# A change to a kernel

A Trainium2 kernel in Tile for eight cores. Each change is traced through the code before it is run; then its result is given, and at the end why.

## The inputs

From the reference program:

~~~python
D_MODEL = 1024
BATCH = 1
SEQ = 1024
DEPTH = 1
GRID_W = 64
CTX_LEN = 256
EPS = 1e-6
RG_WIDTH = D_MODEL
RG_BLOCKS = 16
RG_BLOCK = RG_WIDTH // RG_BLOCKS
RG_C = 8.0
CONV_W = 4
CONV_PAD_LEFT = 2
ML_WIDTH = D_MODEL
ML_HEADS = 4
ML_HEAD_DIM = ML_WIDTH // ML_HEADS
ML_QKV_BLOCK = 4
ML_CHUNK = 64
N_IN = 2 * RG_WIDTH + 2 * ML_WIDTH + 2 * D_MODEL
D_FF = int(math.ceil(8 * D_MODEL / 3 / 256)) * 256
kernel_name = "hybrid_rglru_mlstm_dit_block"
~~~

The reference program's inputs, by name, type and shape, before any split over the cores:

~~~text
x: bfloat16 [1, 1024, 1024]
c: bfloat16 [1, 1024]
ctx: bfloat16 [1, 256, 1024]
c_ctx: bfloat16 [1024]
w_mod: bfloat16 [1, 1024, 6144]
b_mod: bfloat16 [1, 6144]
norm1_g: bfloat16 [1, 1024]
norm2_g: bfloat16 [1, 1024]
w_in: bfloat16 [1, 1024, 6144]
rg_conv_w: bfloat16 [1, 4, 1024]
rg_conv_b: bfloat16 [1, 1024]
rg_wa: bfloat16 [1, 2, 16, 64, 64]
rg_ba: bfloat16 [1, 2, 1024]
rg_wx: bfloat16 [1, 2, 16, 64, 64]
rg_bx: bfloat16 [1, 2, 1024]
rg_lambda: bfloat16 [1, 2, 1024]
ml_conv_w: bfloat16 [1, 4, 1024]
ml_conv_b: bfloat16 [1, 1024]
ml_wq: bfloat16 [1, 256, 4, 4]
ml_wk: bfloat16 [1, 256, 4, 4]
ml_wv: bfloat16 [1, 256, 4, 4]
ml_wi: bfloat16 [1, 2, 3072, 4]
ml_bi: bfloat16 [1, 2, 4]
ml_wf: bfloat16 [1, 2, 3072, 4]
ml_bf: bfloat16 [1, 2, 4]
ml_norm_g: bfloat16 [1, 1024]
ml_skip: bfloat16 [1, 1024]
w_branch_rg: bfloat16 [1, 1024, 1024]
w_branch_ml: bfloat16 [1, 1024, 1024]
w_out: bfloat16 [1, 1024, 1024]
w_ffn_in: bfloat16 [1, 1024, 5632]
w_ffn_out: bfloat16 [1, 2816, 1024]
final_norm_g: bfloat16 [1024]
~~~

## The kernel

This version passes the check below. Parts that the changes do not touch are left out, as marked.

~~~python
from contextlib import ExitStack
import ml_dtypes
import numpy as np
import concourse.bass as bass
import concourse.tile as tile
from concourse import mybir
BF = mybir.dt.bfloat16
F32 = mybir.dt.float32
FR = mybir.dt.float32r
AF = mybir.ActivationFunctionType
ALU = mybir.AluOpType
AX = mybir.AxisListType
# ... lines 13 to 18 left out
NJ = 11
# ... lines 20 to 44 left out
        before = p[:, None] < p[None, :]
# ... lines 46 to 56 left out
def kernel(tc, ins, outs):
    nc = tc.nc
    V, S, P, T, Y = nc.vector, nc.scalar, nc.gpsimd, nc.tensor, nc.sync
    pid = nc.partition_id()
    d = pid % 2
    par = (pid // 2) * 2 + (1 - d)
# ... lines 63 to 68 left out
    with es:
        ps = es.enter_context(tc.psum_pool(name="ps", bufs=8))
        K = es.enter_context(tc.sbuf_pool(name="keep", bufs=1))
        es.enter_context(tc.manual_schedule(engines={ET.PE, ET.Activation, ET.DVE, ET.Pool}))
        A = es.enter_context(tc.sbuf_pool(name="arena", bufs=1))
        def bank(dt=F32, shape=None):
            return ps.tile(shape or [128, 512], dt, name="bank", tag="bank")
        def at(kb, shape, dt, name, bufs=None):
            return A.tile(shape, dt, name=name, offset=int(kb * 1024), bufs=bufs)
        def exchange(dst, src, stream, **pat):
            with tc.collective(replica_groups=GROUP, shared_outs=[dst], sems=1, stream=stream) as cc:
                (r,) = cc.sems
                inc = cc.remote_dma_broadcast_einops(dst, src, remote_sem=r, **pat)
                cc.wait_inc(r, inc, acquire=[dst])
        hp = pid // 2
        cst = K.tile([128, 288], BF, name="cst")
        S.dma_start(out=cst[:], in_=t_cs[:, :])
# ... lines 86 to 89 left out
        V.memset(va2[:], 0.0)
        vb = K.tile([128, 128], BF, name="vb")
        V.memset(vb[:], 0.0)
        rgw = at(41, [128, 2, 2, 128], BF, "rgw")
# ... lines 94 to 100 stand in the diff
        S.dma_start(out=va[0:8, :], in_=ins["c"][0].rearrange("(k p) -> k p", p=128))
        S.dma_start(out=va[8:16, :], in_=ins["c_ctx"][:].rearrange("(k p) -> k p", p=128))
        dum = K.tile([128, 1], F32, name="dum")
        S.activation(dum[:], epsf[:], AF.Silu)
# ... lines 105 to 112 stand in the diff
        Y.dma_start(out=va[16:18, :], in_=ins["b_mod"][0, bass.ds(pid * 256, 256)].rearrange("(k p) -> k p", p=128))
        Y.dma_start(out=va[18:26, :], in_=ins["norm1_g"][0].rearrange("(k p) -> k p", p=128))
        xa = at(0, [128, 10, 1024], BF, "xa")
        win = ins["w_in"][0].rearrange("(k p) n -> p k n", p=128)
        w1 = at(28, [128, 8, 256], BF, "w1")
        identf = K.tile([128, 128], F32, name="identf")
        for s in range(10):
            if s == 2:
                Y.dma_start(out=identf[:], in_=t_ci[:, :])
            if s == 4:
                Y.dma_start(out=w1[:], in_=win[:, :, bass.ds(hp * 256 + 2048, 256)])
            Y.dma_start(out=xa[:, s, :], in_=xv[8 * s : 8 * s + 8, :, :] if s < 8 else ins["ctx"][0, 128 * (s - 8) : 128 * (s - 7), :])
        w1r = at(156.25, [128, 8, 128], BF, "w1r")
        Y.dma_start(out=w1r[:], in_=win[:, :, bass.ds(pid * 128, 128)])
        Y.dma_start(out=vb[19:21, :], in_=ins["rg_lambda"][0])
        for b in range(2):
            Y.dma_start(out=vb[4 + 4 * b : 8 + 4 * b, :], in_=ins["ml_conv_w"][0, :, bass.ds(hp * 256 + b * 128, 128)])
        Y.dma_start(out=vb[13:15, :], in_=ins["ml_conv_b"][0, bass.ds(hp * 256, 256)].rearrange("(b n) -> b n", b=2))
        Y.dma_start(out=vb[0:4, :], in_=ins["rg_conv_w"][0])
        Y.dma_start(out=vb[12:13, :], in_=ins["rg_conv_b"][:, :])
        Y.dma_start(out=vb[15:17, :], in_=ins["rg_ba"][0])
        Y.dma_start(out=vb[17:19, :], in_=ins["rg_bx"][0])
        Y.dma_start(out=vb[21:22, :], in_=ins["ml_norm_g"][:, :])
        Y.dma_start(out=vb[22:23, :], in_=ins["ml_skip"][:, :])
        w4 = K.tile([128, 3, 2, 4], BF, name="w4")
        for q, nm in enumerate(("ml_wq", "ml_wk", "ml_wv")):
            Y.dma_start(out=w4[:, q], in_=ins[nm][0, bass.ds(hp * 64, 64)].rearrange("(b n) i o -> (n i) b o", b=2))
        wgt = K.tile([128, 2, 2, 3, 2, 4], BF, name="wgt")
        for g, nm in enumerate(("ml_wi", "ml_wf")):
            for q in range(2):
                for b in range(2):
                    Y.dma_start(
                        out=wgt[:, g, q, :, b],
                        in_=ins[nm][0, q].rearrange("(q r) h -> r q h", q=3)[bass.ds(hp * 256 + 128 * b, 128)],
                    )
        for g, nm in enumerate(("rg_wa", "rg_wx")):
            for b in range(2):
                Y.dma_start(
                    out=rgw[b * 64 : b * 64 + 64, :, g, b * 64 : b * 64 + 64],
                    in_=ins[nm][0, :, b].rearrange("d i o -> i d o"),
                )
        gbias = K.tile([128, 2], BF, name="gbias")
        Y.dma_start(out=gbias[:, 0:1], in_=ins["ml_bi"][0, 0, :].partition_broadcast(128))
        Y.dma_start(out=gbias[:, 1:2], in_=ins["ml_bf"][0, 0, :].partition_broadcast(128))
        dcf = at(44, [128, 366], F32, "dcf")
        Y.dma_start(out=dcf[:], in_=t_cf[bass.ds(d * 128, 128), :])
        dcb = at(46, [128, 1024], BF, "dcb")
        Y.dma_start(out=dcb[:], in_=t_cb[bass.ds(d * 128, 128), :])
# ... lines 161 to 171 stand in the diff
        P.memset(z8[:], 0.0)
        for t in (ub[:, 0], ub[:, 1], rb[:]):
            P.tensor_copy(t[:, 0:2], z8[:, 0:2])
            P.tensor_copy(t[:, 1026:1029], z8[:, 0:3])
            P.tensor_copy(t[:, 1285:1288], z8[:, 0:3])
        pv = bank(BF, [128, 128])
        T.transpose(pv[:], va[:], identb)
        junk = at(173.25, [128, 1024], BF, "junk")
        V.scalar_tensor_tensor(junk[:], x_t[:], 1.0, x_t[:], op0=ALU.mult, op1=ALU.mult, accum_out=ss[:, 0:1])
        vA = K.tile([128, 128], F32, name="vA")
# ... lines 182 to 192 stand in the diff
            for j in range(nj):
                for k in range(8):
                    T.matmul(pm[:, 2 * j : 2 * j + 2], wt[:, k, j * 128 : (j + 1) * 128], sil[:, k, :], start=(k == 0), stop=(k == 7))
            V.tensor_tensor(
                dst.rearrange("p (j c) -> p j c", c=2),
                pm[:, 0 : 2 * nj].rearrange("p (j c) -> p j c", c=2),
                vA[:, brow : brow + nj].unsqueeze(2).to_broadcast([128, nj, 2]),
                op=ALU.add,
            )
        gat32 = at(48, [128, 8, 1280], FR, "gat32")
        gat = at(88, [128, 8, 1280], BF, "gat")
        def xtile(s):
            pt = bank(BF, [128, 8, 128])
            for k in range(8):
# ... lines 207 to 214 stand in the diff
        V.tensor_copy(mvt[:], mall[:, :, 0:4])
        mv = mvt[:].rearrange("p r (i c) -> p (r i) c", c=2)
        g1n, g2n, gfn = vA[:, 18:26], vA[:, 36:44], vA[:, 44:52]
        s1 = K.tile([128, 8, 2], F32, name="s1")
        for c in range(2):
            V.scalar_tensor_tensor(s1[:, :, c], mv[:, 8:16, c], 1.0, g1n, op0=ALU.add, op1=ALU.mult)
        shb = K.tile([128, 8, 2], BF, name="shb")
# ... lines 222 to 242 stand in the diff
                T.matmul(pb[:, 2 * b : 2 * b + 2], w1[:, k, b * 128 : b * 128 + 128], shb[:, k, :], start=(k == 0), stop=(k == 7))
        bias = K.tile([128, 3, 2], F32, name="bias")
# ... lines 245 to 252 stand in the diff
            V.tensor_tensor(t[:, 0:n], o[:, 0:n], rsb[:, 512 * hh : 512 * hh + n], op=ALU.mult)
            return t[:, 0:n]
        def proj(b, hh):
            n = 256 if hh == 2 else 512
            o = bank()
            for k in range(8):
                w = wl[:, k, b * 128 : b * 128 + 128] if hh < 2 else wc[:, k, b * 128 : b * 128 + 128] if b < 2 else wcr[:, k, :]
                T.matmul(o[:, 0:n], w, gat32[:, k, 512 * hh : 512 * hh + n], start=(k == 0), stop=(k == 7))
            t = evac(o, hh)
            bi = bias[:, b, (1 if hh == 2 else 0) : (2 if hh == 2 else 1)]
            if hh == 2:
                dst = ub[:, b, 1029:1285] if b < 2 else rb[:, 1029:1285]
                S.activation(dst, t, AF.Identity, bias=bi)
            elif b < 2:
                S.activation(ub[:, b, 2 + 512 * hh : 2 + 512 * hh + 512], t, AF.Identity, bias=bi)
            else:
# ... lines 269 to 299 stand in the diff
            for b in range(2):
                V.tensor_tensor(
                    bdn[:, q, b],
                    w4[:, q, b, :].unsqueeze(1).to_broadcast([128, 32, 4]),
                    bmask.unsqueeze(2).to_broadcast([128, 32, 4]),
# ... lines 305 to 319 stand in the diff
            if len(sent) > 1:
                tc.add_manual_dep(
                    t.ins, sent[-2].ins.name, mybir.DependencyInfo(mybir.DependencyClass.Sync, mybir.DependencyReason.DATA), reason="at most two bulk pieces in flight"
                )
            sent.append(t)
        def mat(kb, nm, name):
            t = at(kb, [128, 8, 1024], BF, name)
            for h in range(4):
                bulk(t[:, 2 * h : 2 * h + 2], ins[nm][0].rearrange("(k p) n -> p k n", p=128)[:, 2 * h : 2 * h + 2])
            return t
        fsrc = ins["w_ffn_in"][0].rearrange("(k p) n -> p k n", p=128)
# ... lines 331 to 339 left out
        def ffn_out(j):
            n = 4 if j < 5 else 2
            t = at(gofs[j], [128, n, 1024], BF, f"wfo{j}")
            for a in range(0, n, 2):
                r0 = 512 * j + 128 * a
                bulk(t[:, a : a + 2, :], ins["w_ffn_out"][0, r0 : r0 + 256, :].rearrange("(a p) n -> p a n", p=128))
# ... lines 346 to 348 left out
        def conv(buf, i, seg):
            o = bank()
            base, n = (1027, 256) if seg == 2 else (512 * seg, 512)
            for j in range(4):
# ... lines 353 to 398 stand in the diff
                u0 = 1029 + 128 * c if c < 2 else 2 + 128 * (c - 2)
                for b in range(2):
# ... lines 401 to 450 stand in the diff
        ta = [big[:, 4, :], big[:, 5, :]]
        aa = [big[:, 6, :], big[:, 7, :]]
        hdd = ta
        def rg_tanh(dd):
            for g in range(2):
                for p0, n in ((0, 256), (256, 512), (768, 512)):
                    o = bank()
                    T.matmul(o[:, 0:n], rgw[:, dd, g, :], xrb[:, p0 : p0 + n], start=True, stop=True)
                    S.activation((thr, thi)[g][dd][:, p0 : p0 + n], o[:, 0:n], AF.Tanh, scale=0.5, bias=hb[:, 2 * g + dd : 2 * g + dd + 1])
        qt = at(161.25, [128, 2, 1024], FR, "qt")
        vx = at(173.25, [128, 10, 257], BF, "vx")
        P.memset(vx[:, :, 256:257], 1.0)
        xs = at(130.5, [128, 1024], BF, "xs")
        P.tensor_scalar(xs[:], xcb[:].rearrange("p b t -> p (b t)")[:, bass.ds(d * 1280 + 256, 1024)], ngh[:, 1:2], None, op0=ALU.mult)
        kw = at(178.4375, [128, 10, 256], BF, "kw")
        def do_qt(b, hh):
            o = bank()
            T.matmul(o[:], mqk[:, b, :], xc[:, b, 256 + 512 * hh : 768 + 512 * hh], start=True, stop=True)
            V.tensor_copy(qt[:, b, 512 * hh : 512 * hh + 512], o[:])
        def do_vx(cc):
            o = bank()
            for c2 in range(2):
                c = 2 * cc + c2
                u0 = 1029 + 128 * c if c < 2 else 2 + 128 * (c - 2)
                for b in range(2):
                    T.matmul(o[:, c2 * 256 + b * 128 : c2 * 256 + b * 128 + 128], ub[:, b, u0 : u0 + 128], bdv[:, b, :], start=True, stop=True)
            V.tensor_copy(vx[:, 2 * cc : 2 * cc + 2, 0:256], o[:].rearrange("p (c n) -> p c n", c=2))
            o = bank(BF, [128, 2, 2, 128])
            for c2 in range(2):
                c = 2 * cc + c2
# ... lines 481 to 490 stand in the diff
            o = bank()
            for k in range(8):
                T.matmul(o[:], w2s[:, k, b, :], gat[:, k, 512 * hh : 512 * hh + 512], start=(k == 0), stop=(k == 7))
            S.activation(
                bun[:, 4 * hh : 4 * hh + 4, SLOT[b], :],
                o[:].rearrange("p (s t) -> p s t", s=4),
                AF.Tanh if b else AF.Gelu_apprx_tanh,
# ... lines 498 to 508 stand in the diff
        fx = K.tile([128, 10], F32, name="fx")
# ... lines 510 to 543 stand in the diff
            o = bank()
            T.matmul(o[:, 0 : n * 128], identb, dcb[:, 0 : n * 128], start=True, stop=False)
            for c in range(g0, g1):
                T.matmul(
# ... lines 548 to 555 stand in the diff
        V.tensor_tensor(mx[:], pbm, Mend[:].unsqueeze(1).to_broadcast([128, 10, 10]), op=ALU.add)
        Mp = K.tile([128, 10], F32, name="Mp")
        V.tensor_reduce(Mp[:], mx[:], axis=AX.X, op=ALU.max)
# ... lines 559 to 565 left out
        D = K.tile([128, 4, 10], F32, name="D")
        V.tensor_tensor(D[:, 1], Gc[:], Mi[:], op=ALU.subtract)
        V.tensor_tensor(D[:, 0], Mp[:], Mt[:], op=ALU.subtract)
# ... lines 569 to 576 stand in the diff
        PT = W
        for hh in range(2):
            o = bank()
            T.matmul(o[:], identb, dcb[:, 512:1024], start=True, stop=False)
            for n in range(4):
                c = 2 + 4 * hh + n
                T.matmul(o[:, n * 128 : (n + 1) * 128], nMt[:, c : c + 1].to_broadcast([128, 128]), identf[:], start=False, stop=(n == 3))
            for n in range(4):
                c = 2 + 4 * hh + n
                S.activation(W[:, 4 * hh + n, :], o[:, n * 128 : (n + 1) * 128], AF.Exp, bias=Gc[:, c : c + 1])
            sc = bank()
            for n in range(4):
                c = 4 * hh + n
                for b in range(2):
                    T.matmul(
                        sc[:, n * 128 : (n + 1) * 128],
                        xc[:, b, 256 + c * 128 : 256 + (c + 1) * 128],
# ... lines 594 to 598 left out
            o = bank()
            for n in range(4):
                T.matmul(o[:, n * 128 : (n + 1) * 128], D[:, 0, 2 + 4 * hh + n : 3 + 4 * hh + n].to_broadcast([128, 128]), identf[:], start=True, stop=True)
# ... lines 602 to 608 stand in the diff
        vxf = vx[:].rearrange("p c n -> p (c n)")
        PTf = PT[:].rearrange("p c n -> p (c n)")
        def rg2(dd):
            V.scalar_tensor_tensor(thr[dd], thr[dd], 1.0, ta[dd], op0=ALU.add, op1=ALU.mult)
            S.activation(ta[dd], thr[dd], AF.Sqrt, scale=0.25)
            P.tensor_tensor(thi[dd], thi[dd], ta[dd], op=ALU.mult)
        def rg3(dd):
            hd, a_, b_ = hdd[dd], aa[dd], thi[dd]
            if dd == 0:
                V.tensor_tensor_scan(hd, a_, b_, 0.0, op0=ALU.mult, op1=ALU.add)
            else:
# ... lines 620 to 631 stand in the diff
            Cp, Cn = Cs[(i + 1) % 2], Cs[i % 2]
            if i < 9:
                for b in range(2):
                    o = bank()
                    T.matmul(o[:, 0:257], kwf[:, bass.ds(n * 256 + b * 128, 128)], vxf[:, bass.ds(n * 257, 257)], start=True, stop=True)
                    if i == 0:
                        V.tensor_copy(Cn[:, b, :], o[:, 0:257])
                    else:
                        V.scalar_tensor_tensor(Cn[:, b, :], Cp[:, b, :], D[:, 3, bass.ds(n, 1)], o[:, 0:257], op0=ALU.mult, op1=ALU.add)
            if i >= 2:
                m = n - 2
                oi = bank()
                T.matmul(oi[:, 0:257], PTf[:, bass.ds(m * 128, 128)], vxf[:, bass.ds(n * 257, 257)], start=True, stop=False)
                for b in range(2):
                    T.matmul(oi[:, 0:257], qtb[:, b, bass.ds(m * 128, 128)], Cp[:, b, :], start=False, stop=(b == 1))
                dn = K.tile([128, 1], F32, name="dn", bufs=2)
                V.scalar_tensor_tensor(dn[:], oi[:, 256:257], -1.0, D[:, 2, bass.ds(n, 1)], op0=ALU.mult, op1=ALU.max)
                V.tensor_tensor(dn[:], dn[:], oi[:, 256:257], op=ALU.max)
                V.reciprocal(dn[:], dn[:])
                S.activation(hO[:, bass.ds(m * 256, 256)], oi[:, 0:256], AF.Copy, scale=dn[:])
            if i in extra:
                extra[i]()
        for j in range(3):
# ... lines 655 to 660 stand in the diff
        V.tensor_tensor(
            bun[:, :, 4, :].rearrange("p s (c r) -> p s c r", r=16),
            hdd[0][:, 256:1280].rearrange("p (r s c) -> p s c r", s=8, c=8),
# ... lines 664 to 666 left out
        V.scalar_tensor_tensor(
            bun[:, :, 1, :], bun[:, :, 0, :], 1.0, xs[:].rearrange("p (s t) -> p s t", s=8), op0=ALU.add, op1=ALU.mult
        )
        V.tensor_scalar(bun[:, :, 0, :], bun[:, :, 0, :], 1.0, ngh[:, 0:1], op0=ALU.add, op1=ALU.mult)
        bal = at(183.5, [128, 8, 5, 128], BF, "bal")
        exchange(bal[:].rearrange("p r a t -> p r (a t)"), bun[:].rearrange("p s a t -> p s (a t)"), "bundle", rearrange="R p S f -> S p R f")
        for j in range(3, 10):
            ffn_in(j)
        mvB = mallB[:].rearrange("p r (i c) -> p (r i) c", c=2)
        s2 = K.tile([128, 8], F32, name="s2")
        V.scalar_tensor_tensor(s2[:], mvB[:, 16:24, 0], 1.0, g2n, op0=ALU.add, op1=ALU.mult)
        gate1h = K.tile([128, 8], F32, name="gate1h")
        V.tensor_scalar(gate1h[:], mvB[:, 0:8, 0], 0.5, None, op0=ALU.mult)
        sh2, gate2 = mvB[:, 8:16, 0], mvB[:, 24:32, 0]
        px = bank(BF, [128, 8, 128])
        xT = at(181.5, [128, 8, 128], BF, "xT")
# ... lines 683 to 703 stand in the diff
                mm = 4 * h + m
                T.transpose(o[:, m, :], hn[:, mm // 2, (mm % 2) * 128 : (mm % 2) * 128 + 128], identb)
            V.tensor_tensor(yml[:, 4 * h : 4 * h + 4, :], o[:], bal[:, 4 * h : 4 * h + 4, 0, :], op=ALU.mult)
            V.tensor_tensor(yml[:, 4 * h : 4 * h + 4, :], yml[:, 4 * h : 4 * h + 4, :], bal[:, 4 * h : 4 * h + 4, 1, :], op=ALU.add)
        mix = at(136.0, [128, 8, 128], BF, "mix")
        mrg = at(138.0, [128, 8, 128], F32, "mrg")
        for h in range(2):
# ... lines 711 to 715 left out
            V.scalar_tensor_tensor(mrg[:, 4 * h : 4 * h + 4, :], bal[:, 4 * h : 4 * h + 4, 2, :], 1.0, o[:].rearrange("p (m t) -> p m t", m=4), op0=ALU.add, op1=ALU.mult)
        ffn_in(10)
        ffn_out(0)
        for h in range(2):
            o = bank()
            for m in range(4):
# ... lines 722 to 734 stand in the diff
                h, m = divmod(mm, 4)
                if m == 0:
                    o = bank()
                for k in range(8):
                    T.matmul(o[:, m * 128 : (m + 1) * 128], wo[:, k, mm * 128 : (mm + 1) * 128], mix[:, k, :], start=(k == 0), stop=(k == 7))
                V.scalar_tensor_tensor(x1[:, mm, :], o[:, m * 128 : (m + 1) * 128], gate1h[:, mm : mm + 1], xT[:, mm, :], op0=ALU.mult, op1=ALU.add)
                S.activation(sqb[:, mm, :], x1[:, mm, :], AF.Square)
            if mm > 0:
# ... lines 743 to 758 stand in the diff
                for a in range(2):
# ... lines 760 to 773 stand in the diff
        for mm in range(9):
            if mm < 8:
                h, m = divmod(mm, 4)
                if m == 0:
                    o = bank()
                for j in range(2 * NJ):
                    T.matmul(o[:, m * 128 : (m + 1) * 128], wfo[j // 4][:, j % 4, mm * 128 : (mm + 1) * 128], act[:, j, :], start=(j == 0), stop=(j == 2 * NJ - 1))
                V.scalar_tensor_tensor(x2[:, mm, :], o[:, m * 128 : (m + 1) * 128], gate2[:, mm : mm + 1], x1[:, mm, :], op0=ALU.mult, op1=ALU.add)
                S.activation(sqb[:, mm, :], x2[:, mm, :], AF.Square)
                V.tensor_scalar(xg[:, mm, :], x2[:, mm, :], gfn[:, mm : mm + 1], None, op0=ALU.mult)
# ... lines 784 to 793 stand in the diff
        exchange(oall[:], fin[:], "out", repeat="R p f -> S p R f")
        ov = outs[0][0].rearrange("(r c) e -> c r e", c=64)
        for s in range(8):
            (Y if s % 2 == 0 else S).dma_start(out=ov[8 * s : 8 * s + 8, :, :], in_=oall[:, s, :])
~~~

## The check

Each version is built for the chip and then run in the instruction-level simulator with its race detector on. The run must end, and the outputs must be finite and agree with the reference within bounds. A version can fail by a data race, a semaphore race, a deadlock, NaN or inf, wrong values, a read of memory that it has not written, or a refusal by the build. The simulator fills memory that was never written with NaN and refuses most reads of bytes that still belong to an earlier tile. Tile gives a tile its slot at its first write; tiles of one tag take their slots in the order in which the code first writes them, while other ready work may be reordered; a deadlock over slots is found when the kernel is built. The race detector takes semaphore waits and drains, with what follows from them, as order. Queue order serves between TensorE's matmuls and transposes, except in the row-tile case below; on another engine it does not order a compute instruction's write after an earlier compute instruction's read, whatever the distance. It also counts as data races, when nothing orders them, two engines on one PSUM bank and 32-partition quadrant, reads included; two matmuls from different row tiles of one tiling mode into one bank and quadrant; and two Pool instructions in which different Q7 cores both read or both write the same 16 partitions, the cores being counted from each operand's start partition. A wait on an engine's compute instruction covers its earlier compute instructions. Most reads of SBUF or PSUM bytes last written under another tensor's name are refused, padding included.

## Change 1, to the kernel above

~~~diff
--- before.py
+++ after.py
@@ -94,7 +94,7 @@
         V.memset(rgw[:], 0.0)
         epsf = K.tile([128, 1], F32, name="epsf")
         V.memset(epsf[:], EPS)
-        ss = K.tile([128, 2], F32, name="ss")
+        ss = K.tile([128, 3], F32, name="ss")
         V.memset(ss[:], 1.0)
         onesf = K.tile([128, 128], F32, name="onesf")
         V.memset(onesf[:], 1.0)
@@ -105,8 +105,6 @@
         x_t = K.tile([128, 1024], BF, name="x_t")
         xv = ins["x"][0].rearrange("(r c) e -> c r e", c=64)
         Y.dma_start(out=x_t[:], in_=xv[bass.ds(pid * 8, 8), :, :])
-        cx_t = at(22, [32, 1024], BF, "cx_t")
-        Y.dma_start(out=cx_t[:], in_=ins["ctx"][0, bass.ds(pid * 32, 32), :])
         wmA = at(24, [128, 8, 256], BF, "wmA")
         wmv = ins["w_mod"][0].rearrange("(k p) n -> p k n", p=128)
         Y.dma_start(out=wmA[:], in_=wmv[:, :, bass.ds(pid * 256, 256)])
@@ -161,11 +159,6 @@
         Y.dma_start(out=va2[0:4, :], in_=ins["b_mod"][0, bass.ds(pid * 512 + 2048, 512)].rearrange("(k p) -> k p", p=128))
         Y.dma_start(out=va2[4:12, :], in_=ins["norm2_g"][0].rearrange("(k p) -> k p", p=128))
         Y.dma_start(out=va2[12:20, :], in_=ins["final_norm_g"][:].rearrange("(k p) -> k p", p=128))
-        wmB = at(161.25, [128, 8, 512], BF, "wmB")
-        Y.dma_start(out=wmB[:], in_=wmv[:, :, bass.ds(pid * 512 + 2048, 512)])
-        w2 = at(108, [128, 8, 4, 128], BF, "w2")
-        for b, base in enumerate((1024, 3072, 4096, 5120)):
-            Y.dma_start(out=w2[:, :, b, :], in_=win[:, :, bass.ds(pid * 128 + base, 128)])
         ub = at(136, [128, 2, 1288], FR, "ub")
         rb = at(188.5, [128, 1288], BF, "rb")
         z8 = K.tile([128, 8], F32, name="z8")
@@ -182,11 +175,9 @@
         V.tensor_copy(vA[:, 0:26], pv[:, 0:26])
         sil = K.tile([128, 8, 2], BF, name="sil")
         S.activation(sil[:].rearrange("p k c -> p c k"), vA[:, 0:16].rearrange("p (c k) -> p c k", c=2), AF.Silu)
-        junk2 = at(175.25, [32, 1024], BF, "junk2")
-        V.scalar_tensor_tensor(junk2[:], cx_t[:], 1.0, cx_t[:], op0=ALU.mult, op1=ALU.mult, accum_out=ss[0:32, 1:2])
-        mmine = K.tile([128, 6], F32, name="mmine")
-        rs = mmine[:, 4:6]
-        S.activation(rs, ss[:], AF.Sqrt, scale=1.0 / 1024, bias=epsf[:])
+        mmine = K.tile([128, 5], F32, name="mmine")
+        rs = mmine[:, 4:5]
+        S.activation(rs, ss[:, 0:1], AF.Sqrt, scale=1.0 / 1024, bias=epsf[:])
         V.reciprocal(rs, rs)
         def mods(wt, nj, dst, brow):
             pm = bank()
@@ -207,8 +198,13 @@
                 T.transpose(pt[:, k, :], xa[:, s, k * 128 : k * 128 + 128], identb)
             (V.tensor_copy if s % 2 else S.copy)(gat32[:, :, 128 * s : 128 * s + 128], pt[:])
         mods(wmA, 2, mmine[:, 0:4], 16)
-        mall = K.tile([128, 8, 6], F32, name="mall")
+        mall = K.tile([128, 8, 5], F32, name="mall")
         exchange(mall[:], mmine[:], "mods", repeat="R p f -> S p R f")
+        wmB = at(161.25, [128, 8, 512], BF, "wmB")
+        P.dma_start(out=wmB[:], in_=wmv[:, :, bass.ds(pid * 512 + 2048, 512)])
+        w2 = at(108, [128, 8, 4, 128], BF, "w2")
+        for b, base in enumerate((1024, 3072, 4096, 5120)):
+            P.dma_start(out=w2[:, :, b, :], in_=win[:, :, bass.ds(pid * 128 + base, 128)])
         for s in range(6):
             xtile(s)
         mvt = K.tile([128, 8, 4], F32, name="mvt")
@@ -222,21 +218,18 @@
         wl = at(116, [128, 8, 384], FR, "wl")
         wc = at(128, [128, 8, 256], FR, "wc")
         wcr = at(169.25, [128, 8, 128], FR, "wcr")
+        V.tensor_copy(shb[:], mv[:, 0:8, :])
         for k in range(8):
-            V.tensor_scalar(wl[:, k, 0:256], w1[:, k], s1[:, k, 0:1], None, op0=ALU.mult)
-        V.tensor_copy(shb[:], mv[:, 0:8, :])
+            if k in (2, 5, 7):
+                S.activation(wl[:, k, 0:256], w1[:, k], AF.Copy, scale=s1[:, k, 0:1])
+            else:
+                V.tensor_scalar(wl[:, k, 0:256], w1[:, k], s1[:, k, 0:1], None, op0=ALU.mult)
         rsb = at(183.5, [128, 1280], F32, "rsb")
         for h in range(2):
             o = bank()
             for r_ in range(4):
                 T.matmul(o[:, r_ * 128 : (r_ + 1) * 128], mall[:, 4 * h + r_, 4:5].to_broadcast([128, 128]), identf[:], start=True, stop=True)
             S.copy(rsb[:, 512 * h : 512 * h + 512], o[:])
-        o = bank()
-        for r_ in range(8):
-            T.matmul(o[:, r_ * 32 : (r_ + 1) * 32], mall[0:32, r_, 5:6].to_broadcast([32, 128]), identf[0:32, 0:32], start=True, stop=True)
-        S.copy(rsb[:, 1024:1280], o[:, 0:256])
-        for s in range(6, 8):
-            xtile(s)
         pb = bank()
         for b in range(2):
             for k in range(8):
@@ -245,8 +238,6 @@
         V.tensor_copy(bias[:, 0:2], pb[:, 0:4].rearrange("p (j c) -> p j c", c=2))
         def gat_scale(eng, k):
             eng.tensor_tensor(gat[:, k, :], gat32[:, k, :], rsb[:], op=ALU.mult)
-        for k in range(8):
-            S.activation(wc[:, k], w1[:, k], AF.Copy, scale=s1[:, k, 1:2])
         def evac(o, hh):
             n = 256 if hh == 2 else 512
             t = at(191.25, [128, 512], F32, "ev", bufs=2)
@@ -269,31 +260,36 @@
                 dst = rb[:, 2:1026].rearrange("p (r c) -> p c r", c=64)[:, 32 * hh : 32 * hh + 32, :]
                 S.activation(dst, t.rearrange("p (c r) -> p c r", r=16), AF.Identity, bias=bi)
         proj(0, 0)
+        for s in range(6, 8):
+            xtile(s)
         proj(1, 0)
         for s in range(8, 10):
+            S.activation(junk[:], xa[:, s, :], AF.Square, accum_out=ss[:, s - 7 : s - 6])
+        rsc = K.tile([128, 2], F32, name="rsc")
+        S.activation(rsc[:], ss[:, 1:3], AF.Sqrt, scale=1.0 / 1024, bias=epsf[:])
+        V.reciprocal(rsc[:], rsc[:])
+        for s in range(8, 10):
             xtile(s)
-        for k in range(6):
+        o = bank()
+        for r_ in range(2):
+            T.matmul(o[:, r_ * 128 : (r_ + 1) * 128], rsc[:, r_ : r_ + 1].to_broadcast([128, 128]), identf[:], start=True, stop=True)
+        S.copy(rsb[:, 1024:1280], o[:, 0:256])
+        for k in range(8):
+            S.activation(wc[:, k], w1[:, k], AF.Copy, scale=s1[:, k, 1:2])
+        S.activation(dum[:], epsf[:], AF.Silu)
+        for k in range(5):
             gat_scale(P, k)
-        for k in range(8):
-            V.tensor_scalar(wl[:, k, 256:384], w1r[:, k], s1[:, k, 0:1], None, op0=ALU.mult)
         pvb = bank(BF, [128, 128])
         T.transpose(pvb[:], vb[:], identb)
         vB = K.tile([128, 128], F32, name="vB")
         V.tensor_copy(vB[:], pvb[:])
         rgcb, mlcb = vB[:, 12:13], vB[:, 13:15]
         proj(0, 1)
-        kap = K.tile([128, 2], F32, name="kap")
-        S.activation(kap[:], vB[:, 19:21], AF.Exp, scale=-1.0)
-        S.activation(kap[:], kap[:], AF.Ln, bias=1.0)
-        S.activation(dum[:], epsf[:], AF.Silu)
         cdr = at(36, [128, 4, 128], BF, "cdr")
         cdm = at(32, [128, 2, 4, 128], FR, "cdm")
         for b in range(2):
             for j in range(4):
                 V.tensor_scalar(cdm[:, b, j, :], identb, vB[:, 4 + 4 * b + j : 5 + 4 * b + j], None, op0=ALU.mult)
-        proj(0, 2)
-        for k in range(8):
-            S.activation(wcr[:, k], w1r[:, k], AF.Copy, scale=s1[:, k, 1:2])
         proj(1, 1)
         bdn = at(37, [128, 3, 2, 32, 4], BF, "bdn")
         for q in range(3):
@@ -305,15 +301,55 @@
                     op=ALU.mult,
                 )
         bd = [[bdn[:, q, b].rearrange("p n o -> p (n o)") for b in range(2)] for q in range(3)]
-        proj(1, 2)
+        proj(0, 2)
+        pb = bank()
+        for k in range(8):
+            T.matmul(pb[:, 0:2], w1r[:, k, :], shb[:, k, :], start=(k == 0), stop=(k == 7))
+        V.tensor_copy(bias[:, 2], pb[:, 0:2])
+        for k in range(8):
+            V.tensor_scalar(wl[:, k, 256:384], w1r[:, k], s1[:, k, 0:1], None, op0=ALU.mult)
         pbt = bank(BF, [128, 6, 128])
         for q in range(3):
             for b in range(2):
                 T.transpose(pbt[:, 2 * q + b, :], bd[q][b], identb)
         bdt = at(38.5, [128, 6, 128], BF, "bdt")
         V.tensor_copy(bdt[:], pbt[:])
+        wgo = K.tile([128, 3, 2, 4, 2, 2], BF, name="wgo")
+        for g in range(2):
+            for b in range(2):
+                for q in range(3):
+                    V.tensor_scalar(
+                        wgo[:, q, b, :, :, g],
+                        wgt[:, g, :, q, b].rearrange("p d h -> p h d"),
+                        1.0 / 32 if q == 1 else 0.5,
+                        None,
+                        op0=ALU.mult,
+                    )
+        wgf = wgo[:].rearrange("p q b h d g -> p q b (h d g)")
+        proj(1, 2)
+        pg = bank()
+        for b in range(2):
+            T.matmul(pg[:, 32 * b : 32 * b + 16], bdt[:, b, :], wgf[:, 0, b, :], start=True, stop=False)
+            T.matmul(pg[:, 32 * b : 32 * b + 16], bdt[:, 2 + b, :], wgf[:, 1, b, :], start=False, stop=True)
+            T.matmul(pg[:, 32 * b + 16 : 32 * b + 32], bdt[:, 4 + b, :], wgf[:, 2, b, :], start=True, stop=True)
+        gxu = K.tile([128, 64], FR, name="gxu")
+        V.tensor_copy(gxu[:], pg[:, 0:64])
+        pqk = bank()
+        for b in range(2):
+            T.matmul(pqk[:, b * 128 : (b + 1) * 128], bdt[:, b, :], bdt[:, 2 + b, :], start=True, stop=True)
+        mqk = at(40, [128, 2, 128], FR, "mqk")
+        V.tensor_scalar(mqk[:], pqk[:, 0:256].rearrange("p (b n) -> p b n", b=2), 1.0 / 16, None, op0=ALU.mult)
+        bdv = at(43, [128, 2, 128], FR, "bdv")
+        for b in range(2):
+            V.tensor_copy(bdv[:, b, :], bd[2][b])
         for j in range(4):
             V.tensor_scalar(cdr[:, j, :], identb, vB[:, j : j + 1], None, op0=ALU.mult)
+        gbf = K.tile([128, 2], F32, name="gbf")
+        V.tensor_copy(gbf[:], gbias[:])
+        hb = K.tile([128, 4], F32, name="hb")
+        V.tensor_scalar(hb[:], vB[:, 15:19], 0.5, None, op0=ALU.mult)
+        ngh = K.tile([128, 2], F32, name="ngh")
+        V.tensor_scalar(ngh[:], vB[:, 21:23], 0.5, None, op0=ALU.mult)
         sent = []
         def bulk(out, in_):
             t = Y.dma_start(out=out, in_=in_)
@@ -353,46 +389,12 @@
                 T.matmul(o[:, 0:n], cdr[:, j, :] if i == 0 else cdm[:, i - 1, j, :], buf[:, base + j : base + j + n], start=(j == 0), stop=(j == 3))
             return o, n
         segpos = {0: 256, 1: 768, 2: 0}
-        pb = bank()
-        for k in range(8):
-            T.matmul(pb[:, 0:2], w1r[:, k, :], shb[:, k, :], start=(k == 0), stop=(k == 7))
-        V.tensor_copy(bias[:, 2], pb[:, 0:2])
         xc = at(146.25, [128, 2, 1280], FR, "xc")
-        xcb = at(156.25, [128, 2, 1280], BF, "xcb")
         def mlconv(b):
             for seg in (2, 0, 1):
                 o, n = conv(ub[:, b], 1 + b, seg)
                 p0 = segpos[seg]
                 S.activation(xc[:, b, p0 : p0 + n], o[:, 0:n], AF.Silu, bias=mlcb[:, b : b + 1])
-                P.tensor_copy(xcb[:, b, p0 : p0 + n], xc[:, b, p0 : p0 + n])
-        mlconv(0)
-        gat_scale(V, 6)
-        pqk = bank()
-        for b in range(2):
-            T.matmul(pqk[:, b * 128 : (b + 1) * 128], bdt[:, b, :], bdt[:, 2 + b, :], start=True, stop=True)
-        mqk = at(40, [128, 2, 128], FR, "mqk")
-        V.tensor_scalar(mqk[:], pqk[:, 0:256].rearrange("p (b n) -> p b n", b=2), 1.0 / 16, None, op0=ALU.mult)
-        wgo = K.tile([128, 3, 2, 4, 2, 2], BF, name="wgo")
-        for g in range(2):
-            for b in range(2):
-                for q in range(3):
-                    V.tensor_scalar(
-                        wgo[:, q, b, :, :, g],
-                        wgt[:, g, :, q, b].rearrange("p d h -> p h d"),
-                        1.0 / 32 if q == 1 else 0.5,
-                        None,
-                        op0=ALU.mult,
-                    )
-        wgf = wgo[:].rearrange("p q b h d g -> p q b (h d g)")
-        proj(2, 0)
-        pg = bank()
-        for b in range(2):
-            T.matmul(pg[:, 32 * b : 32 * b + 16], bdt[:, b, :], wgf[:, 0, b, :], start=True, stop=False)
-            T.matmul(pg[:, 32 * b : 32 * b + 16], bdt[:, 2 + b, :], wgf[:, 1, b, :], start=False, stop=True)
-            T.matmul(pg[:, 32 * b + 16 : 32 * b + 32], bdt[:, 4 + b, :], wgf[:, 2, b, :], start=True, stop=True)
-        gxu = K.tile([128, 64], FR, name="gxu")
-        V.tensor_copy(gxu[:], pg[:, 0:64])
-        mlconv(1)
         def gate_half(part):
             pgt = bank()
             for c in range(10):
@@ -401,50 +403,36 @@
                     src = xc[:, b, c * 128 : (c + 1) * 128] if part == 0 else ub[:, b, u0 : u0 + 128]
                     T.matmul(pgt[:, c * 16 : c * 16 + 16], src, gxu[:, 32 * b + 16 * part : 32 * b + 16 * part + 16], start=(b == 0), stop=(b == 1))
             return pgt[:, 0:160].rearrange("p (c s g) -> p s c g", s=8, g=2)
+        mlconv(0)
+        mlconv(1)
+        for k in range(8):
+            S.activation(wcr[:, k], w1r[:, k], AF.Copy, scale=s1[:, k, 1:2])
+        gat_scale(V, 6)
         gpu = K.tile([128, 8, 10, 2], F32, name="gpu")
         V.tensor_copy(gpu[:], gate_half(1))
-        proj(2, 1)
-        proj(2, 2)
+        proj(2, 0)
         gpm = K.tile([128, 8, 10, 2], F32, name="gpm")
         V.tensor_tensor(gpm[:], gate_half(0), gpu[:], op=ALU.add)
         gpa = K.tile([128, 8, 20], F32, name="gpa")
         exchange(gpa[:], gpm[:].rearrange("p s c g -> p s (c g)"), "gates", rearrange="R p S f -> S p R f")
-        bdv = at(43, [128, 2, 128], FR, "bdv")
+        xcb = at(156.25, [128, 2, 1280], BF, "xcb")
         for b in range(2):
-            V.tensor_copy(bdv[:, b, :], bd[2][b])
-        gbf = K.tile([128, 2], F32, name="gbf")
-        V.tensor_copy(gbf[:], gbias[:])
-        xrb = at(132.5, [128, 1280], BF, "xrb")
-        for seg in (2, 0, 1):
-            o, n = conv(rb[:], 0, seg)
-            p0 = segpos[seg]
-            S.activation(xrb[:, p0 : p0 + n], o[:, 0:n], AF.Identity, bias=rgcb)
+            P.tensor_copy(xcb[:, b, :], xc[:, b, :])
+        gat_scale(P, 5)
         pvl = bank(BF, [128, 128])
         T.transpose(pvl[:], va2[:], identb)
         V.tensor_copy(vA[:, 32:52], pvl[:, 0:20])
         mmB = K.tile([128, 8], F32, name="mmB")
         mods(wmB, 4, mmB[:], 32)
-        mallB = K.tile([128, 8, 8], F32, name="mallB")
-        exchange(mallB[:], mmB[:], "modsB", repeat="R p f -> S p R f")
-        gat_scale(V, 7)
         w2s = w2
         pb2 = bank()
         for b in range(4):
             for k in range(8):
                 T.matmul(pb2[:, 2 * b : 2 * b + 2], w2[:, k, b, :], shb[:, k, :], start=(k == 0), stop=(k == 7))
-        for k in range(8):
-            V.tensor_scalar(w2s[:, k], w2[:, k], s1[:, k, 0:1], None, op0=ALU.mult)
         bias2 = K.tile([128, 4], F32, name="bias2")
         V.tensor_copy(bias2[:], pb2[:, 0:8:2])
         halfb = K.tile([128, 4], F32, name="halfb")
         V.tensor_scalar(halfb[:], bias2[:], 0.5, None, op0=ALU.mult)
-        nkap = K.tile([128, 2], F32, name="nkap")
-        V.tensor_scalar(nkap[:], kap[:], -4.0, None, op0=ALU.mult)
-        V.tensor_scalar(kap[:], kap[:], 4.0, None, op0=ALU.mult)
-        hb = K.tile([128, 4], F32, name="hb")
-        V.tensor_scalar(hb[:], vB[:, 15:19], 0.5, None, op0=ALU.mult)
-        ngh = K.tile([128, 2], F32, name="ngh")
-        V.tensor_scalar(ngh[:], vB[:, 21:23], 0.5, None, op0=ALU.mult)
         big = at(48, [128, 8, 1280], F32, "big")
         thr = [big[:, 0, :], big[:, 2, :]]
         thi = [big[:, 1, :], big[:, 3, :]]
@@ -481,10 +469,10 @@
                 for b in range(2):
                     T.transpose(o[:, c2, b, :], xcb[:, b, c * 128 : (c + 1) * 128], identb)
             V.tensor_copy(kw[:, 2 * cc : 2 * cc + 2, :], o[:].rearrange("p c b n -> p c (b n)"))
-        rg_tanh(0)
         for b in range(2):
             for hh in range(2):
                 do_qt(b, hh)
+        proj(2, 1)
         bun = at(136, [128, 8, 5, 128], BF, "bun")
         SLOT = (4, 0, 2, 3)
         def lat_proj(b, hh):
@@ -498,11 +486,10 @@
                 scale=0.5 if b else 1.0,
                 bias=halfb[:, b : b + 1] if b else bias2[:, 0:1],
             )
-        for cc in range(5):
-            do_vx(cc)
         tri, eend = dcf[:, 0:128], dcf[:, 128:256]
         pbm = dcf[:, 256:356].rearrange("p (a b) -> p a b", a=10)
         bef = dcf[0:10, 356:366]
+        S.activation(dum[:], epsf[:], AF.Exp)
         gs = K.tile([128, 20], F32, name="gs")
         V.tensor_reduce(gs[:], gpa[:].rearrange("p r f -> p f r"), axis=AX.X, op=ALU.add)
         gv = gs[:].rearrange("p (c g) -> p c g", g=2)
@@ -510,34 +497,41 @@
         V.tensor_scalar(fx[:], gv[:, :, 1], gbf[:, 1:2], None, op0=ALU.add)
         sp = K.tile([128, 10], F32, name="sp")
         V.scalar_tensor_tensor(sp[:], fx[:], -1.0, fx[:], op0=ALU.mult, op1=ALU.max)
+        kap = K.tile([128, 2], F32, name="kap")
+        S.activation(kap[:], vB[:, 19:21], AF.Exp, scale=-1.0)
         S.activation(sp[:], sp[:], AF.Exp, scale=-1.0)
         S.activation(sp[:], sp[:], AF.Ln, bias=1.0)
+        S.activation(kap[:], kap[:], AF.Ln, bias=1.0)
         S.activation(dum[:], epsf[:], AF.Exp)
         li = K.tile([128, 10], F32, name="li")
         V.tensor_scalar(li[:], gv[:, :, 0], gbf[:, 0:1], None, op0=ALU.add)
-        V.scalar_tensor_tensor(thi[0], thi[0], 1.0, xrb[:], op0=ALU.add, op1=ALU.mult)
+        for k in range(8):
+            V.tensor_scalar(w2s[:, k], w2[:, k], s1[:, k, 0:1], None, op0=ALU.mult)
+        proj(2, 2)
         lf = K.tile([128, 10], F32, name="lf")
         V.scalar_tensor_tensor(lf[:], fx[:], 0.0, sp[:], op0=ALU.min, op1=ALU.subtract)
+        nkap = K.tile([128, 2], F32, name="nkap")
+        V.tensor_scalar(nkap[:], kap[:], -4.0, None, op0=ALU.mult)
+        V.tensor_scalar(kap[:], kap[:], 4.0, None, op0=ALU.mult)
         o = bank()
         T.matmul(o[0:10, 0:128], lf[:], onesf[:], start=True, stop=True)
         totb = K.tile([10, 128], F32, name="totb")
         V.tensor_copy(totb[:], o[0:10, 0:128])
+        do_vx(0)
         o2 = bank()
         T.matmul(o2[:, 0:10], tri, lf[:], start=True, stop=False)
         T.matmul(o2[:, 0:10], totb[:], bef, start=False, stop=True)
-        rg_tanh(1)
-        lat_proj(1, 0)
-        lat_proj(1, 1)
-        def rg1(dd):
-            S.activation(ta[dd], thr[dd], AF.Tanh, scale=kap[:, dd : dd + 1], bias=kap[:, dd : dd + 1])
-            S.activation(aa[dd], thr[dd], AF.Exp, scale=nkap[:, dd : dd + 1], bias=nkap[:, dd : dd + 1])
-            P.tensor_tensor(thr[dd], aa[dd], aa[dd], op=ALU.mult)
-        rg1(0)
+        xrb = at(132.5, [128, 1280], BF, "xrb")
+        for seg in (2, 0, 1):
+            o, n = conv(rb[:], 0, seg)
+            p0 = segpos[seg]
+            S.activation(xrb[:, p0 : p0 + n], o[:, 0:n], AF.Identity, bias=rgcb)
         Bc = K.tile([128, 10], F32, name="Bc")
         V.tensor_copy(Bc[:], o2[:, 0:10])
         Gc = K.tile([128, 10], F32, name="Gc")
         V.tensor_tensor(Gc[:], li[:], Bc[:], op=ALU.subtract)
-        V.scalar_tensor_tensor(thi[1], thi[1], 1.0, xrb[:], op0=ALU.add, op1=ALU.mult)
+        do_vx(1)
+        rg_tanh(0)
         Ml = K.tile([128, 10], F32, name="Ml")
         for g0, g1 in ((0, 4), (4, 8), (8, 10)):
             n = g1 - g0
@@ -548,8 +542,12 @@
                     o[:, (c - g0) * 128 : (c - g0 + 1) * 128], Gc[:, c : c + 1].to_broadcast([128, 128]), identf[:], start=False, stop=(c == g1 - 1)
                 )
             V.tensor_reduce(Ml[:, g0:g1], o[:, 0 : n * 128].rearrange("p (c s) -> p c s", s=128), axis=AX.X, op=ALU.max)
+        do_vx(2)
+        rg_tanh(1)
         o = bank()
         T.matmul(o[:, 0:10], eend, Ml[:], start=True, stop=True)
+        do_vx(3)
+        do_vx(4)
         Mend = K.tile([128, 10], F32, name="Mend")
         V.tensor_copy(Mend[:], o[:, 0:10])
         mx = K.tile([128, 10, 10], F32, name="mx")
@@ -569,8 +567,13 @@
         V.tensor_tensor(D[:, 2], nMt[:], Bc[:], op=ALU.subtract)
         V.tensor_tensor(D[:, 3], Mp[:], Mi[:], op=ALU.subtract)
         S.activation(D[:], D[:], AF.Exp)
-        lat_proj(2, 0)
-        for c in range(10):
+        def rg1(dd):
+            S.activation(ta[dd], thr[dd], AF.Tanh, scale=kap[:, dd : dd + 1], bias=kap[:, dd : dd + 1])
+            S.activation(aa[dd], thr[dd], AF.Exp, scale=nkap[:, dd : dd + 1], bias=nkap[:, dd : dd + 1])
+            P.tensor_tensor(thr[dd], aa[dd], aa[dd], op=ALU.mult)
+        rg1(0)
+        lat_proj(1, 0)
+        for c in (0, 1, 2, 9, 3, 8, 4, 7, 5, 6):
             V.tensor_scalar(kw[:, c, :], kw[:, c, :], D[:, 1, c : c + 1], None, op0=ALU.mult)
         qtb = at(169.25, [128, 2, 1024], BF, "qtb")
         W = at(124, [128, 8, 128], BF, "W")
@@ -602,7 +605,9 @@
             for b in range(2):
                 V.tensor_tensor(qtb[:, b, 512 * hh : 512 * hh + 512], qt[:, b, 512 * hh : 512 * hh + 512], o[:], op=ALU.mult)
         rg1(1)
-        lat_proj(2, 1)
+        lat_proj(1, 1)
+        for dd in range(2):
+            V.scalar_tensor_tensor(thi[dd], thi[dd], 1.0, xrb[:], op0=ALU.add, op1=ALU.mult)
         hO = at(120, [128, 8 * 256], BF, "hO")
         Cs = [at(126 + 1.0625 * i, [128, 2, 257], BF, f"C{i}") for i in range(2)]
         kwf = kw[:].rearrange("p c n -> p (c n)")
@@ -620,12 +625,12 @@
                 V.tensor_tensor_scan(hd[:, 255::-1], a_[:, 255::-1], b_[:, 255::-1], 0.0, op0=ALU.mult, op1=ALU.add)
                 V.tensor_tensor_scan(hd[:, 1279:255:-1], a_[:, 1279:255:-1], b_[:, 1279:255:-1], hd[:, 0:1], op0=ALU.mult, op1=ALU.add)
         extra = {
-            0: lambda: (lat_proj(3, 0), rg2(0)),
-            2: lambda: (lat_proj(3, 1), rg2(1)),
-            4: lambda: lat_proj(0, 0),
-            5: lambda: rg3(0),
-            6: lambda: lat_proj(0, 1),
-            7: lambda: rg3(1),
+            0: lambda: (lat_proj(2, 0), rg2(0)),
+            1: lambda: lat_proj(2, 1),
+            2: lambda: (lat_proj(3, 0), rg2(1)),
+            3: lambda: lat_proj(3, 1),
+            5: lambda: (lat_proj(0, 0), rg3(0)),
+            7: lambda: (lat_proj(0, 1), rg3(1)),
         }
         for i in range(10):
             n = i + d * (1 - 2 * i) if i < 2 else i + d * (11 - 2 * i)
@@ -655,6 +660,8 @@
             ffn_in(j)
         ffn_out(5)
         wo = mat(32, "w_out", "wo")
+        mallB = K.tile([128, 8, 8], F32, name="mallB")
+        exchange(mallB[:], mmB[:], "modsB", repeat="R p f -> S p R f")
         H = at(116, [128, 8, 256], BF, "H")
         exchange(H[:], hO[:].rearrange("p (s f) -> p s f", s=8), "h", rearrange="R p S f -> S p R f")
         V.tensor_tensor(hdd[0][:, 256:1280], hdd[0][:, 256:1280], hdd[1][:, 256:1280], op=ALU.add)
@@ -683,21 +690,21 @@
         for k in range(8):
             T.transpose(px[:, k, :], x_t[:, k * 128 : (k + 1) * 128], identb)
         V.tensor_copy(xT[:], px[:])
-        hsum = at(142.0, [128, 4, 2, 128], F32, "hsum")
+        hsum = at(146.25, [128, 4, 2, 128], F32, "hsum")
         V.tensor_tensor(hsum[:].rearrange("p h a n -> p h (a n)"), H[:, 0::2, :], H[:, 1::2, :], op=ALU.add)
-        st = at(178.0, [128, 4, 6], F32, "st")
-        ag = at(178.25, [128, 4, 2], F32, "ag")
+        st = at(176.75, [128, 4, 6], F32, "st")
+        ag = at(177.0, [128, 4, 2], F32, "ag")
         hf = hsum[:].rearrange("p h a n -> p h (a n)")
         for h in range(4):
             V.bn_stats(st[:, h, :], hf[:, h, :])
             V.bn_aggr(ag[:, h, :], st[:, h, :])
-        hr = at(178.5, [128, 4], F32, "hr")
+        hr = at(177.25, [128, 4], F32, "hr")
         S.activation(hr[:], ag[:, :, 1], AF.Sqrt, bias=epsf[:])
         V.reciprocal(hr[:], hr[:])
-        hn = at(146.0, [128, 4, 256], BF, "hn")
+        hn = at(150.25, [128, 4, 256], BF, "hn")
         for h in range(4):
             V.tensor_scalar(hn[:, h, :], hf[:, h, :], ag[:, h, 0:1], hr[:, h : h + 1], op0=ALU.subtract, op1=ALU.mult)
-        yml = at(148.0, [128, 8, 128], BF, "yml")
+        yml = at(152.25, [128, 8, 128], BF, "yml")
         for h in range(2):
             o = bank(BF, [128, 4, 128])
             for m in range(4):
@@ -722,13 +729,13 @@
                 mm = 4 * h + m
                 for k in range(8):
                     T.matmul(o[:, m * 128 : (m + 1) * 128], wbm[:, k, mm * 128 : (mm + 1) * 128], yml[:, k, :], start=(k == 0), stop=(k == 7))
-            mml = at(150.0, [128, 4, 128], F32, "mml", bufs=2)
+            mml = at(142.0, [128, 4, 128], F32, "mml", bufs=2)
             V.scalar_tensor_tensor(mml[:], bal[:, 4 * h : 4 * h + 4, 3, :], 1.0, o[:].rearrange("p (m t) -> p m t", m=4), op0=ALU.add, op1=ALU.mult)
             V.tensor_tensor(mix[:, 4 * h : 4 * h + 4, :], mml[:], mrg[:, 4 * h : 4 * h + 4, :], op=ALU.add)
         ffn_out(1)
         ffn_out(2)
-        x1 = at(154.0, [128, 8, 128], F32, "x1")
-        sqb = at(158.0, [128, 8, 128], BF, "sqb")
+        x1 = at(154.25, [128, 8, 128], F32, "x1")
+        sqb = at(158.25, [128, 8, 128], BF, "sqb")
         osum = bank()
         for mm in range(9):
             if mm < 8:
@@ -743,16 +750,16 @@
                 T.matmul(osum[:, 0:128], onesb, sqb[:, mm - 1, :], start=(mm == 1), stop=(mm == 8))
         ffn_out(3)
         ffn_out(4)
-        r2 = at(177.5, [128, 128], F32, "r2")
+        r2 = at(176.25, [128, 128], F32, "r2")
         S.activation(r2[:], osum[:, 0:128], AF.Sqrt, scale=1.0 / 1024, bias=epsf[:])
         V.reciprocal(r2[:], r2[:])
-        hT = at(160.0, [128, 8, 128], BF, "hT")
+        hT = at(160.25, [128, 8, 128], BF, "hT")
         for m in range(8):
-            z = at(174.0, [128, 128], F32, "z", bufs=3)
+            z = at(172.75, [128, 128], F32, "z", bufs=3)
             V.scalar_tensor_tensor(z[:], x1[:, m, :], s2[:, m : m + 1], r2[:], op0=ALU.mult, op1=ALU.mult)
             S.activation(hT[:, m, :], z[:], AF.Identity, bias=sh2[:, m : m + 1])
         S.activation(dum[:], epsf[:], AF.Silu)
-        act = at(162.0, [128, 2 * NJ, 128], BF, "act")
+        act = at(162.25, [128, 2 * NJ, 128], BF, "act")
         for j in range(NJ):
             o = bank()
             for g in range(2):
@@ -760,14 +767,14 @@
                     q = 2 * g + a
                     for k in range(8):
                         T.matmul(o[:, q * 128 : (q + 1) * 128], wfi[j][:, k, g, a * 128 : (a + 1) * 128], hT[:, k, :], start=(k == 0), stop=(k == 7))
-            sg = at(167.5, [128, 256], BF, "sg", bufs=2)
+            sg = at(167.75, [128, 256], BF, "sg", bufs=2)
             S.activation(sg[:], o[:, 0:256], AF.Silu)
             V.tensor_tensor(act[:, 2 * j : 2 * j + 2, :].rearrange("p a t -> p (a t)"), sg[:], o[:, 256:512], op=ALU.mult)
         for j in range(6):
             if j not in wfo:
                 ffn_out(j)
         S.activation(dum[:], epsf[:], AF.Sqrt)
-        x2 = at(168.5, [128, 8, 128], F32, "x2")
+        x2 = at(168.75, [128, 8, 128], F32, "x2")
         osum2 = bank()
         oT = [bank(F32, [128, 4, 128]) for _ in range(2)]
         xg = at(64, [128, 8, 128], F32, "xg")
@@ -784,10 +791,10 @@
             if mm > 0:
                 T.matmul(osum2[:, 0:1], sqb[:, mm - 1, :], onesb[:, 0:1], start=(mm == 1), stop=(mm == 8))
                 T.transpose(oT[(mm - 1) // 4][:, (mm - 1) % 4, :], xg[:, mm - 1, :], identf[:])
-        r3 = at(178.75, [128, 1], F32, "r3")
+        r3 = at(177.5, [128, 1], F32, "r3")
         S.activation(r3[:], osum2[:, 0:1], AF.Sqrt, scale=1.0 / 1024, bias=epsf[:])
         V.reciprocal(r3[:], r3[:])
-        fin = at(175.5, [128, 1024], BF, "fin")
+        fin = at(174.25, [128, 1024], BF, "fin")
         V.tensor_scalar(fin[:, 0:512], oT[0][:].rearrange("p a t -> p (a t)"), r3[:], None, op0=ALU.mult)
         S.activation(fin[:, 512:1024], oT[1][:].rearrange("p a t -> p (a t)"), AF.Copy, scale=r3[:])
         oall = at(48, [128, 8, 1024], BF, "oall")
~~~

### Trace

1. The hunks, in order.
- `ss` grows to [128,3]; `cx_t` is dropped. The loads of `wmB` (161.25) and `w2` (108) leave the Sync queue and return on Pool after the "mods" exchange.
- `mmine` goes from 6 columns to 5, `mall` to [128,8,5]; `junk2` is dropped.
- `wl` is scaled by ScalarE for k = 2, 5, 7. The 32-token context matmuls leave `rsb`, `wc` moves, and `xtile(6..7)` move behind `proj(0, 0)`.
- Context sums go through `junk` into `ss[:, 1:3]`, then `rsc`, then `rsb[:, 1024:1280]`. The Pool `gat_scale` loop shrinks from 6 trips to 5. `kap` moves later; `wcr` moves.
- `wgo`, `gxu`, `mqk`, `bdv`, `gbf`, `hb`, `ngh` and the `bias[:, 2]` matmuls move earlier.
- `mlconv`, the `gat_scale` calls, `proj(2, *)`, `xcb`, `xrb` and `mallB` are reordered.
- `rg_tanh`, `do_vx`, `lat_proj`, `rg1`, the `thi` products and `extra` are reordered.
- Tail arena offsets shift (`hsum` to 146.25, `x1` to 154.25, `fin` to 174.25 and others).

2. Context norm. Does each column of `ss` have a writer before the read? `V.memset(ss[:], 1.0)` covers all three columns, and column 0 comes from `x_t`. For s = 8 and 9 the slice `ss[:, s - 7 : s - 6]` is 1:2 and 2:3. `rsc` reads 1:3. The two [128,128] matmuls fill bank columns 0:256, which go to `rsb[:, 1024:1280]`. `evac` first reads that range with hh = 2, in `proj(0, 2)`, which is later. `junk` (173.25 to 175.25) stays clear of `wcr` (169.25 to 173.25), and `vx` is first written afterwards. Closed.

3. `mall` width. `mvt` takes 0:4 and the row-scale matmul takes 4:5; nothing printed still reads 5:6. Closed by those slices.

4. `xcb` (156.25 to 161.25) lies over `w1r` (156.25 to 158.25). Could a reader of `w1r` follow the first write of `xcb`? The readers are the `bias[:, 2]` matmuls, the `wl[:, k, 256:384]` scaling and the `wcr` copies. All are issued before `P.tensor_copy(xcb[:, b, :], xc[:, b, :])`, so no cycle forms.

5. `big` (48 to 88) lies over `gat32` (48 to 88). The last readers of `gat32` are now `proj(2, 1)` and `proj(2, 2)`. The first write of `big` is in `rg_tanh(0)`, issued after `do_vx(1)`, which follows `proj(2, 2)`. The order holds.

6. `bun` (136 to 146) lies over `ub` (136 to 146.06). `do_vx` reads `ub` for cc = 0 to 4. The last call, `do_vx(4)`, precedes `lat_proj(1, 0)`, the first writer of `bun`. `qt` over `wmB` closes the same way, since `mods(wmB, 4, ...)` precedes `do_qt`. `xrb` and `xs` over `wc` follow `proj(1, 2)`; `W` over `wl` follows `proj(2, 1)`.

7. `gat`, written only by `eng.tensor_tensor(gat[:, k, :], gat32[:, k, :], rsb[:], op=ALU.mult)`. Are all eight slices still written? Before: Pool takes k = 0 to 5 from `range(6)`, then `gat_scale(V, 6)` and `gat_scale(V, 7)`. After: `for k in range(5)` gives 0 to 4 on Pool, `gat_scale(V, 6)` gives 6, and `gat_scale(P, 5)` gives 5. The `gat_scale(V, 7)` line sits in the hunk headed `-401,50 +403,36`. That hunk has 9 added lines: two `mlconv`, two for `wcr`, `gat_scale(V, 6)`, `proj(2, 0)`, `xcb`, its copy, and `gat_scale(P, 5)`. With 27 other unchanged lines, the new side reaches 36 only if `gat_scale(V, 7)` is removed, and the old side then has 27 + 23 = 50. Both totals agree with the header. No added line calls it with 7.

8. Who reads slice 7? `lat_proj` runs `for k in range(8):` with `T.matmul(o[:], w2s[:, k, b, :], gat[:, k, 512 * hh : 512 * hh + 512], ...)`. Its first call is `lat_proj(1, 0)`: k = 0 is written, k = 4 is written by Pool, and k = 7 reads `gat[:, 7, 0:512]`. That slice lies at 88 + 7 × 2.5 = 105.5 to 108 KiB. `w2` begins at 108 and `gat32` ends at 88, so neither touches it. No printed line writes those bytes under the name `gat`. The left-out ranges lie in unrelated blocks (mask setup, FFN load helpers, the `Mp` sequence, the score loop). The read therefore meets bytes never written under that name.

9. `w2s` is scaled in place by `V.tensor_scalar(w2s[:, k], w2[:, k], ...)`. Its unscaled reader, the `pb2` matmul, comes earlier, and `lat_proj` comes later. Closed by issue order and Tile's dependencies.

10. `mallB` is exchanged after `ffn_out(5)` and `wo`; its first read, `mvB[:, 16:24, 0]`, is later. `mmB` is a kept tile. Closed.

11. Tail offsets: `hsum` 146.25–150.25, `hn` to 152.25, `yml` to 154.25, `x1` to 158.25, `sqb` to 160.25, `hT` to 162.25, `act` (22 × 256 B = 5.5 KiB) to 167.75, `sg` to 168.75, `x2` to 172.75, `z` to 174.25, `fin` to 176.25, `r2` to 176.75. These abut without overlap. `mml`, 142 to 146, sits on `bun`, already exchanged.

12. `extra` still calls `lat_proj` for blocks 2, 3 and 0 with both halves, and blocks 1 are called outside it, so every slot of `bun` is produced once. `rg2(0)`, `rg2(1)`, `rg3(0)` and `rg3(1)` keep their order after the `thi` products.

13. Weighing: the overlaps in steps 4 to 6 and 11 close by issue order. The missing eighth slice of `gat` is certain on every schedule and is met at the first `lat_proj`, before any output depends on it. A refused read of unwritten memory is the expected first failure; NaN in the bank would be its consequence if the read were allowed.

Verdict before the run: it reads memory that it has not written, or goes out of bounds (chance of passing: 4 in 100).

### Result

The version read memory that it had not written, or went out of bounds.

~~~text
concourse.bass_interp.WorkerFailure: Worker process crashed during simulation: 1 (exit code 1), 2 (exit code 1), 3 (exit code 1), 4 (exit code 1), 5 (exit code 1), 6 (exit code 1), 7 (exit code 1), 8 (exit code 1)
Worker 1 raised RuntimeError: Attempt to read data for sbuf tensor gat_217 (id: 34) accessed memory that's uninitialized
(The other workers' errors are in this exception's `raised`, and on stderr.)
~~~

## Trying a fix

Steps 7 and 8 found this fault. The message names `gat` (`gat_217`), the tile whose slice 7 lost its only writer, `gat_scale(V, 7)`, while `lat_proj(1, 0)` still reads k = 7. A repair must supply that one write after `rsb` is complete and before `big` replaces `gat32`.

~~~diff
--- before.py
+++ after.py
@@ -425,4 +425,5 @@
         mmB = K.tile([128, 8], F32, name="mmB")
         mods(wmB, 4, mmB[:], 32)
+        gat_scale(V, 7)
         w2s = w2
         pb2 = bank()
~~~

With 0 to 4 and 5 on Pool and 6 and 7 on VectorE, all eight slices are written. At the new line both `gat32` and `rsb` are complete, and `rg_tanh(0)`, the first writer of `big`, comes later. No bank or arena space is added. The remaining risk is a fault that the crash hid, in the reordered slots, the tail offsets or the regions of left-out lines; the printed overlaps close, so it weighs little. Chance of passing: 86 in 100.

The patched version passed the check.

The run confirms that slice 7's missing product was the fault: one added `gat_scale(V, 7)` lets the version pass, though the patched version was not run on a chip. It cures the fault by supplying the real data and adds no order beyond that. It gives up only the dropping of that VectorE call; slice 5 is computed on Pool, as it was before the change, only later in the code. No hunk of the change was tested alone.

## Why change 1 failed

The deciding rule, that most reads of unwritten memory are refused, this matmul's among them, comes from the check's description and the message. Before the change, two VectorE calls completed the range that Pool's loop began, so the full loop of `lat_proj` was safe.

By the code, a chip would be harmed too (not run): whatever bytes lay there would enter all four projections as one eighth of the contraction, giving wrong latents.

The trace in hindsight. The forecast was right. Steps 7 and 8 decided it. Step 12 is false: "every slot of `bun` is produced once". With `SLOT = (4, 0, 2, 3)`, `lat_proj` never fills slot 1; a later `V.scalar_tensor_tensor` does, and slots 4 and 0 are written a second time. Its "still" is wrong for block 2 too: before the change `extra` held only blocks 3 and 0. Neither touches the finding. Step 8 partly rests on a guess, that the left-out ranges "lie in unrelated blocks"; the message bears it out for `gat`. The pass of the patched version, with only slice 7 restored, supports the closings of the overlap steps in the simulator alone.

To carry over. When a change splits or moves a set of per-slice calls between engines, list every index called before and after, and compare the list with the full range that the consumer's loop reads.
